# A change to a kernel

A Trainium2 kernel in raw Bass. Each change is traced through the code before it is run; then its result is given, and at the end why.

## The inputs

From the reference program:

~~~python
D_MODEL = 1024
BATCH = 1
SEQ = 256
DEPTH = 1
LRU_WIDTH = 1024
LRU_HEADS = 16
LRU_HEAD_DIM = LRU_WIDTH // LRU_HEADS
LRU_CONV = 4
LRU_C = 8.0
HYENA_WIDTH = 1024
HYENA_ORDER = 2
HYENA_CONV = 3
FILTER_EMB = 33
FILTER_BANDS = (FILTER_EMB - 1) // 2
FILTER_HIDDEN = 64
DECAY_FAST = 0.3
DECAY_SLOW = 1.5
DECAY_TARGET = 1e-2
N_BRANCHES = 2
IN_COLS = 2 * LRU_WIDTH + (HYENA_ORDER + 1) * HYENA_WIDTH + N_BRANCHES * D_MODEL
N_EXPERTS = 16
CAPACITY_FACTOR = 2
D_FF_EXPERT = 2 * D_MODEL
EPS = 1e-6
DEPTH_2 = 2
CHUNK = 64
N_MEM = 256
HEAD_DIM = 64
A_HEADS = 6
A_WIDTH = A_HEADS * HEAD_DIM
A_DECAY_LORA = 32
A_ICLR_LORA = 32
A_VRES_LORA = 32
A_GATE_LORA = 64
A_GN_EPS = 64e-5
A_PROJ = 3 * A_WIDTH + A_DECAY_LORA + A_ICLR_LORA + A_GATE_LORA
B_HEADS = 6
B_WIDTH = B_HEADS * HEAD_DIM
B_PREV_CHUNKS = 8
B_BAND = (B_PREV_CHUNKS + 1) * CHUNK
REL_MAX = 256
N_REL = CHUNK - 1 + REL_MAX + 1
C_GROUPS = 4
C_GROUP_DIM = 64
C_WIDTH = C_GROUPS * C_GROUP_DIM
X_HEADS = 4
def setup_inputs(seed=0):
    out = dict(first_inputs(seed))
    for name, value in second_inputs(seed + 1).items():
        if name != "x":
            out[name + "_2"] = value
    return out
def setup_inputs(seed=0):
    import zlib
    import numpy as np
    out = dict(_drawn_inputs(seed))
    spreads = {}
    factors = {'g_mix': 3.905,
     'lru_b_r': 8.0,
     'lru_b_i': 8.0,
     'conv_b_b': 8.0,
     'filt_b1': 5.806,
     'filt_b2': 2.816,
     'filt_freq': 8.0,
     'g_ffn': 3.399,
     'g_final': 4.459,
     'a_k_k_2': 8.0,
     'a_gn_b_2': 6.207,
     'b_q_gain_2': 5.756,
     'b_k_gain_2': 5.164,
     'norm_cross_2': 4.269,
     'norm_mem_2': 2.908,
     'x_q_gain_2': 4.378,
     'x_k_gain_2': 4.433}
    for name, (base, spread) in spreads.items():
        noise = np.random.default_rng([zlib.crc32(name.encode()), seed]).standard_normal(out[name].shape)
        drawn = base * np.exp(spread * noise) if base else spread * noise
        out[name] = __import__('jax').numpy.asarray(drawn.astype(out[name].dtype))
    for name, factor in factors.items():
        out[name] = (out[name] * factor).astype(out[name].dtype)
    return out
~~~

## The kernel

This version passes the check below. Parts that the changes do not touch are left out, as marked.

~~~python
import math
from contextlib import ExitStack
import numpy as np
import concourse.bass as bass
from concourse import mybir
F32 = mybir.dt.float32
F32R = mybir.dt.float32r
ALU = mybir.AluOpType
ACT = mybir.ActivationFunctionType
AXX = mybir.AxisListType.X
P = 128
T = 256
TT = T // P
# ... lines 14 to 22 left out
LAYERS = 2
FF = 2816
FSTEPS = FF // 256
AW = 384
HP = AW // P
# ... lines 28 to 30 left out
STATES = T // CH - 1
# ... lines 32 to 35 left out
    cols, at = {}, 0
# ... lines 37 to 47 left out
        cols[n] = at
# ... lines 49 to 51 left out
    cols, at = {}, 0
# ... lines 53 to 55 left out
        cols[n] = at
# ... lines 57 to 59 left out
    cols, n = constant_columns()
# ... lines 61 to 96 left out
    tt = np.linspace(0.0, 1.0, T, dtype=f4)[:, None]
# ... lines 98 to 100 left out
    lo, hi = math.log(1e-2) / 1.5, math.log(1e-2) / 0.3
# ... lines 102 to 104 left out
    plan = []
    for part, first, count in (("a_x", 0, 4), ("hy_v", 8, 4), ("hy_x1", 12, 4), ("hy_x2", 16, 4),
                               ("a_gate", 4, 4), ("gates", 20, 8)):
        plan += [(part, i, "w_in", first + i) for i in range(count)]
    for part in ("w_a_out", "w_b_out", "w_o"):
        plan += [(part, i, part, i) for i in range(4)]
    moe = len(plan)
    after = []
# ... lines 113 to 126 left out
class Banks:
    def __init__(self, plan, banks, sems, by_slot=()):
        self.banks, self.sems, self.reader, self.count, self.at = banks, sems, [], [], {}
        self.nth, made = {}, 0
        seen = {"act": 0, "dve": 0, "fa": 0, "seam": 0, None: 0}
        for g, (key, reader) in enumerate(plan):
# ... lines 133 to 138 left out
    def bank(self, key):
        return self.banks[self.at[key] % 4]
    def was_read(self, eng, key):
        g = self.at[key]
        eng.wait_ge(self.sems[self.reader[g]], self.count[g])
    def claim(self, pe, key):
        g = self.at[key]
        assert g == self.next, (key, g, self.next)
        self.next += 1
# ... lines 148 to 153 stand in the diff
                                ("a_gate", 4, "act"), ("gates", 8, "act"),
# ... lines 155 to 157 left out
    def ffn(l, which):
        for f in range(FSTEPS + 1):
            if f < FSTEPS:
                plan.extend(((which, l, "gu", f, tt), "dve") for tt in range(TT))
            if f:
# ... lines 163 to 170 stand in the diff
def pair_order():
# ... lines 172 to 182 left out
def small_plan():
    plan = []
    def add(reader, *key):
        plan.append((key, reader))
    add("act", "norm", "g_mix")
    for part in ("v", "x1"):
# ... lines 189 to 210 left out
    for tt in range(TT):
# ... lines 212 to 220 left out
    for l in range(LAYERS):
# ... lines 222 to 229 left out
        for tt in range(TT):
# ... lines 231 to 237 left out
        for tt in range(TT):
            add("dve", "k_tr", l, tt)
# ... lines 240 to 261 stand in the diff
                         ("P8", "act"), ("DT", "dve"), ("Q8", "dve"), ("rs", "dve"), ("TR", "act"), ("X1", "act"),
                         ("BV", "act"), ("Q32", "dve"), ("bonus", "dve"), ("WU", "act")):
# ... lines 264 to 272 stand in the diff
                add("dve", "M", l, tt, c)
# ... lines 274 to 279 stand in the diff
        seam(f"norm_cross{l}")
# ... lines 281 to 293 left out
def program(nc, A, out):
    ctx = ExitStack()
    with ctx:
        def sb(name, shape, dt=F32):
# ... lines 298 to 303 left out
        def S(name):
            if name not in sems:
                sems[name] = ctx.enter_context(nc.semaphore(name))
            return sems[name]
# ... lines 308 to 313 left out
        sq = sb("sq", [P, KD, T])
        rstd = sb("rstd", [P, T])
        tiny = sb("tiny", [P, 64])
# ... lines 317 to 319 left out
        (e_hi0, hi0), (e_hi1, hi1), (e_lo0, lo0), (e_lo1, lo1) = (
            shared(f"e_{n}", SLOT, [(n, [P, SLOT])]) for n in ("w_hi0", "w_hi1", "w_lo0", "w_lo1"))
        w_hi, w_lo = (hi0, hi1), (lo0, lo1)
        hx, h_cut = shared("hx", 2 * KD * T, [("h_cut", [P, 2, KD, T])])
        h_hi, h_lo = h_cut[:, 0, :, :], h_cut[:, 1, :, :]
        h = sq
        SCR = 96 * 256
        scr, halves = shared("scr", SCR, [("halves", [P, 2 * KD * T])])
        ctx.enter_context(nc.sbuf_tensor("scr_rest", [P, SCR - 2 * KD * T], F32))
        psd = [ctx.enter_context(nc.psum_tensor(f"psd{i}", [P, 512], F32)) for i in range(4)]
        psx = [ctx.enter_context(nc.psum_tensor(f"psx{i}", [P, 512], F32)) for i in range(4)]
        def at(kib, *shape, parts=P):
            n = math.prod(shape)
            v = scr[0:parts, int(kib * 256):int(kib * 256) + n]
            assert kib * 256 + n <= SCR
            names = " ".join("abcd"[:len(shape)])
            return v if len(shape) == 1 else v.rearrange(
                f"p ({names}) -> p {names}", **{k: s for k, s in zip("abcd", shape)})
        def pc(name, i=0, lo=0, hi=P):
            return par[lo:hi, PCOL[name] + i:PCOL[name] + i + 1]
        def cst(name, n):
            return con[:, CCOL[name]:CCOL[name] + n]
        ident, ones, bones = cst("ident", P), cst("ones", P), cst("bones", P)
        eps_col = con[:, CCOL["eps"]:CCOL["eps"] + 1]
        gneps_col = con[:, CCOL["gneps"]:CCOL["gneps"] + 1]
        plan, MOE, after = stream_plan()
        AFTER = MOE + EXPERTS * ESLOTS
        SN = {(k, i): n for n, (k, i, _, _) in enumerate(plan)}
        SN.update({(k, i): AFTER + n for n, (k, i, _, _) in enumerate(after)})
        dense_slots = [n for n in range(AFTER + len(after)) if not MOE <= n < AFTER]
        dense_at = {n: j for j, n in enumerate(dense_slots)}
# ... lines 351 to 360 left out
        d_read = {"act": S("dense_read_act"), "dve": S("dense_read_dve"), "fa": S("fa_cut")}
        x_read = {"act": S("small_read_act"), "dve": S("small_read_dve"), "seam": S("seam_read")}
        DB = Banks(dense_plan(), psd, d_read)
        XB = Banks(small_plan(), psx, x_read, [(which, l, 3) for l in range(LAYERS) for which in ("ffn1", "ffn2")])
        def slot_of(key):
            return SN[key if key in SN else (key, key[3])]
        def d_ready(eng, key):
            eng.wait_ge(slots_done, slot_of(key) + 1)
            return DB.bank(key)
# ... lines 370 to 375 stand in the diff
            after_seam.update({f"norm_ffn1{l}": (("ffn1", l, "gu", 0), 0), f"norm_mix{l}": (("mix_in", l), 0),
                               f"norm_cross{l}": (("x_q", l), 0), f"norm_ffn2{l}": (("ffn2", l, "gu", 0), 0)})
# ... lines 378 to 389 left out
            def upto(self, n, half=1):
                while self.next < 2 * len(dense_slots) and (dense_slots[self.next // 2], self.next % 2) <= (n, half):
                    j, h_ = divmod(self.next, 2)
                    if h_ == 0 and j >= 2 and dense_slots[j] >= AFTER > dense_slots[j - 2]:
                        self.eng.wait_ge(slots_done, FREE + ERING_CUT + 4)
                    elif h_ == 0 and j >= 2:
                        self.eng.wait_ge(slots_done, dense_slots[j - 2] + 1)
                    self.cut(j, dense_slots[j], h_)
                    self.next += 1
# ... lines 399 to 407 left out
        def m2(bank):
            return bank[:, :].rearrange("p (m t) -> p m t", m=2)
        def tri(bank, n=P):
            return bank[:, 0:HP * n].rearrange("p (q n) -> p q n", q=HP)
# ... lines 412 to 419 left out
        def hx_at(kib, *shape):
            n = math.prod(shape)
            names = " ".join("abcd"[:len(shape)])
            return hx[:, int(kib * 256):int(kib * 256) + n].rearrange(
                f"p ({names}) -> p {names}", **{k: s for k, s in zip("abcd", shape)})
# ... lines 425 to 448 left out
        kv = nc.dram_tensor("kv", (LAYERS, 8, P, 512), F32, kind="Internal").ap()
# ... lines 450 to 452 left out
        ycat, pb, ts = at(0, 8, T), at(8, NPB, T), at(29, 10, T)
# ... lines 454 to 465 stand in the diff
        yc2, spread = sq[:, 0:2, :].rearrange("p a t -> p (a t)")[:, 0:AW], at(90, 6, 64)
        sqf = sq[:, :, :].rearrange("p a t -> p (a t)")
        bonus_in, bonus_out = pb[:, 9:12, :], pb[:, 12:15, :]
# ... lines 469 to 477 stand in the diff
        mn_hi, mn_lo = mn_cut[:, 0, :, :], mn_cut[:, 1, :, :]
# ... lines 479 to 483 left out
        x_rows = x[:, :, :].rearrange("p a t -> p (a t)").rearrange("p (t d) -> p t d", t=TT)
# ... lines 485 to 498 left out
        def _(pe):
            def done(ins):
                ins.then_inc(x_done, 1)
# ... lines 502 to 888 left out
            for l in range(LAYERS):
# ... lines 890 to 958 left out
                for k in range(KD):
                    c = slice(k * P, (k + 1) * P)
                    mm = three(b[:, 0, :], [w_hi[j % 2][:, c], w_lo[j % 2][:, c]],
# ... lines 962 to 1014 stand in the diff
                        src = {"a": al, "b": be, "k": kt, "v": ts[:, 6:9, :]}[x_]
                        if tt == 0 and x_ == "v":
                            pe.wait_ge(S("v_made"), l + 1)
                        elif tt == 0:
                            pe.wait_ge(S("rw_scaled"), 4 * l + "abk".index(x_) + 1)
                        b = XB.claim(pe, ("rw_tr", l, tt, x_))
                        for q in range(HP):
                            mm = pe.transpose(tri(b)[:, q, :], src[:, q, tt * P:(tt + 1) * P], ident)
                        done(mm)
# ... lines 1024 to 1060 left out
                def mix_out_part(tt, ks, flag, first=False, last=False):
# ... lines 1062 to 1064 left out
                    for k in ks:
                        slot, kh = mix_slots[1 - k // 4]
                        w = pair_cut(slot)
                        rest_cut(slot)
# ... lines 1069 to 1076 stand in the diff
                                w(p)
                            b = XB.claim(pe, (name, l, tt, p))
# ... lines 1079 to 1097 left out
                    pair("A", al, be)
# ... lines 1099 to 1107 stand in the diff
                    mats("P4T", "P2", mat("P2T"))
# ... lines 1109 to 1135 stand in the diff
                    wu = MATS["WU"]
# ... lines 1137 to 1171 left out
                    def from_chunks():
                        for w in after("DT"):
                            w(0)
                            w(1)
                        b = XB.claim(pe, ("Y", l, tt))
                        for q in range(HP):
                            for p in range(2):
                                pe.matmul(tri(b)[rows[p], q, :], wu[p][:, q, 64:128], MATS["CT"][p][:, q, :],
                                          start=(q == 0), stop=False, skip_group_check=True)
                            for p in range(2):
                                pe.matmul(tri(b)[rows[p], q, :], vh[q][p], MATS["DT"][p][:, q, :], start=False,
                                          stop=False, skip_group_check=True)
                        return b
                    for c in range(4 - tt):
                        XB.was_read(pe, ("M", l, tt, c))
                    if tt == 0:
# ... lines 1188 to 1193 stand in the diff
                            mm = from_state(b, g)
# ... lines 1195 to 1287 left out
        def _(act):
            def read(ins):
                ins.then_inc(x_read["act"], 1)
            def copy(o, i):
                return act.activation(o, i, ACT.Copy)
# ... lines 1293 to 1594 left out
            for l in range(LAYERS):
# ... lines 1596 to 1610 left out
                for i in range(11):
# ... lines 1612 to 1631 left out
                    if i == 8:
# ... lines 1633 to 1639 left out
                        act.activation(e3, be[:, :, :], ACT.Exp, scale=-rate).then_inc(S("decay_exp"), 1)
                        act.activation(e2, kt[:, :, :], ACT.Exp, scale=rate).then_inc(S("decay_exp"), 1)
                        act.activation(e1, kt[:, :, :], ACT.Exp, scale=-rate).then_inc(S("decay_exp"), 1)
                    if i == 9 and l:
                        for n in range(2):
# ... lines 1645 to 1677 stand in the diff
                        read(copy(ab[:, :, 0:64], tri(b).rearrange("p q (h n) -> p (q h) n", h=2)))
                    elif x_ == "k":
                        read(copy(km[:, :, :], tri(b)))
                    else:
                        read(copy(v_tm[:, tt, :], b[:, 0:AW]))
                def from_chunks(tt):
                    b = x_ready(act, "Y", l, tt)
                    read(copy(yy[:, :, tt * P:(tt + 1) * P], tri(b)))
                def gn_square(tt):
                    act.wait_ge(S("y_mean"), 2 * l + tt + 1)
                    act.activation(yc2.rearrange("p (q t) -> p q t", q=HP), yy[:, :, tt * P:(tt + 1) * P],
                                   ACT.Square).then_inc(S("yc_sq"), 1)
                def gn_root(tt):
# ... lines 1691 to 1705 stand in the diff
                                ab_p = ab[:, :, :].rearrange("p (q h) n -> p q h n", h=2)
# ... lines 1707 to 1722 stand in the diff
                    copy(h_hi[:, 0:3, tok], ycat[:, 0:3, tok]).then_inc(S("mix_hi"), 1)
# ... lines 1724 to 1757 left out
        def _(dve):
            def read(ins):
                ins.then_inc(x_read["dve"], 1)
            def dread(ins):
                ins.then_inc(d_read["dve"], 1)
            def tt_(o, a, b, op):
                return dve.tensor_tensor(o, a, b, op)
# ... lines 1765 to 1789 left out
            def norm(g, dst=None, src=None, halves_=(h_hi, h_lo), within=None, mid=None):
# ... lines 1791 to 1795 left out
                for i in range(5):
                    if i < 4:
                        for k in (2 * i, 2 * i + 1):
                            ins = dve.scalar_tensor_tensor(out=dst[:, k, :], in0=src[:, k, :], scalar=pc(g, k),
# ... lines 1800 to 1808 left out
            def seam_lo(g, i, hi, lo):
# ... lines 1810 to 1812 left out
                for c in range(4):
                    ins = dve.scalar_tensor_tensor(out=lo[:, c, :], in0=b[:, c * P:(c + 1) * P], scalar=pc(g, 4 * (i // 2) + c),
# ... lines 1815 to 2241 left out
            for l in range(LAYERS):
# ... lines 2243 to 2265 left out
                for i in range(10):
# ... lines 2267 to 2305 left out
                    if i == 9:
                        for tt in range(TT):
                            b, tok = tri(x_ready(dve, "k_tr", l, tt)), slice(tt * P, (tt + 1) * P)
                            read(dve.scalar_tensor_tensor(out=pb[:, 13:16, tok], in0=pb[:, 13:16, tok], scalar=gain,
                                                          in1=b, op0=ALU.mult, op1=ALU.mult))
                        dve.drain().then_inc(S("qk_ready"), 1)
                        dve.wait_ge(S("decay_exp"), 3 * l + 1)
                        dve.scalar_tensor_tensor(out=al[:, :, :], in0=kk, scalar=-1.0, in1=e3, op0=ALU.mult,
                                                 op1=ALU.mult).then_inc(S("rw_scaled"), 1)
# ... lines 2315 to 2348 stand in the diff
                def masked(tt, name, n=64):
                    for p in range(2):
                        b = tri(x_ready(dve, name, l, tt, p), n)
# ... lines 2352 to 2364 stand in the diff
                    end = (g + 1) * CH - 1
                    dread(tt_(Xs[:, g, :, :], b, e1[:, :, end:end + 1].broadcast_to([P, HP, 64]), ALU.mult))
                def gn_centre(tt):
                    tok = slice(tt * P, (tt + 1) * P)
# ... lines 2369 to 2379 left out
                def gn_finish(tt):
                    tok = slice(tt * P, (tt + 1) * P)
# ... lines 2382 to 2389 left out
                def bonus():
                    for i in range(2):
                        b, m = m2(x_ready(dve, "bonus", l, 0, i)), 2 - i
                        two = slice(2 * i, 2 * i + m)
                        read(tt_(bonus_out[:, two, :], b[:, 0:m, :], v_[:, two, :], ALU.mult))
                    dve.drain()
# ... lines 2396 to 2404 left out
                for tt in range(TT):
                    tok = slice(tt * P, (tt + 1) * P)
                    b = tri(x_ready(dve, "rw_tr", l, tt, "b"))
                    read(dve.tensor_copy(bm[:, :, :], b))
                    masked(tt, "A")
# ... lines 2410 to 2456 stand in the diff
                gn_finish(1)
                mix_lo(1).then_inc(S("mix_cat"), 1)
                def evict(part, slots, i):
                    half, tt = divmod(i, 2)
                    if (part, half) == ("mix_rows", 0):
                        dve.wait_ge(slots_done, slot_of(((slots, l), 1)) + 1)
# ... lines 2463 to 2503 left out
        def _(pool):
# ... lines 2505 to 2543 left out
            for l in range(LAYERS):
# ... lines 2545 to 2551 left out
                v_, vf = ts[:, 6:9, :], v_first
                pool.wait_ge(S("ts_made"), l + 1)
                if l:
# ... lines 2555 to 2561 stand in the diff
                    pool.tensor_copy(vf, v_)
                pool.drain().then_inc(S("v_made"), 1)
# ... lines 2564 to 2711 left out
        "mix_out": np.stack([tiles(w) for w in a["w_out_2"]]),
# ... lines 2713 to 2719 left out
    for which in ("ffn1", "ffn2"):
# ... lines 2721 to 2732 left out
~~~

## The check

Each version is built for the chip and then run in the instruction-level simulator with its race detector on. The run must end, and the outputs must be finite and agree with the reference within bounds. A version can fail by a data race, a semaphore race, a deadlock, NaN or inf, wrong values, a read of memory that it has not written, or a refusal by the build. The simulator fills memory that was never written with NaN and refuses most reads of bytes that still belong to an earlier tile. The race detector takes semaphore waits and drains, with what follows from them, as order. Queue order serves between TensorE's matmuls and transposes, except in the row-tile case below; on another engine it does not order a compute instruction's write after an earlier compute instruction's read, whatever the distance. It also counts as data races, when nothing orders them, two engines on one PSUM bank and 32-partition quadrant, reads included; two matmuls from different row tiles of one tiling mode into one bank and quadrant; and two Pool instructions in which different Q7 cores both read or both write the same 16 partitions, the cores being counted from each operand's start partition. A wait on an engine's compute instruction covers its earlier compute instructions. Most reads of SBUF or PSUM bytes last written under another tensor's name are refused, padding included.

## Change 1, to the kernel above

~~~diff
--- before.py
+++ after.py
@@ -148,6 +148,13 @@
         if g >= 4 and self.reader[g - 4]:
             pe.wait_ge(self.sems[self.reader[g - 4]], self.count[g - 4])
         return self.banks[g % 4]
+def attention_banks(early):
+    if early:
+        return [("av_tr", 0, "act"), ("av_tr", 1, "act"), ("score", 0, "dve"), ("score", 1, "dve"), ("score", 2, "dve"),
+                ("prob_tr", 0, "act"), ("score", 3, "dve"), ("prob_tr", 1, "act"), ("score", 4, "dve"),
+                ("prob_tr", 2, "act"), ("score", 5, "dve"), ("prob_tr", 3, "act")]
+    return [("prob_tr", 4, "act"), ("prob_tr", 5, "act"), ("att", 0, "act"), ("att", 1, "act"), ("att", 2, "act"),
+            ("pool", 0, "act"), ("att_share", 0, "dve"), ("att_share", 1, "dve")]
 def dense_plan():
     plan = []
     for part, count, reader in (("a_x", 4, "dve"), ("hy_v", 4, "dve"), ("hy_x1", 4, "dve"), ("hy_x2", 4, "dve"),
@@ -163,8 +170,12 @@
                 plan.append(((which, l, "tr", f - 1), "fa"))
     for l in range(LAYERS):
         ffn(l, "ffn1")
-        for part, count, reader in (("mix_in", 11, "dve"), ("state", STATES, "dve"), ("mix_rows", 4, "dve"),
-                                    ("x_q", 4, "dve"), ("x_rows", 4, "dve")):
+        plan += [((("mix_in", l), i), "dve") for i in range(11)]
+        plan += [((part, l, i), reader) for part, i, reader in attention_banks(True)]
+        plan += [((("state", l), i), "dve") for i in range(4)]
+        plan += [((part, l, i), reader) for part, i, reader in attention_banks(False)]
+        plan += [((("state", l), i), "dve") for i in range(4, STATES)]
+        for part, count, reader in (("mix_rows", 4, "dve"), ("x_q", 4, "dve"), ("x_rows", 4, "dve")):
             plan += [(((part, l), i), reader) for i in range(count)]
         ffn(l, "ffn2")
     return plan
@@ -240,22 +251,10 @@
         if l:
             for i in range(2):
                 add("act", "vup", l, i)
-        add("act", "av_tr", l, 0)
-        add("act", "av_tr", l, 1)
-        for step in range(8):
-            if step < 6:
-                add("dve", "score", l, step)
-            if step > 1:
-                add("act", "prob_tr", l, step - 2)
-        for q in range(HP):
-            add("act", "att", l, q)
-        add("act", "pool", l)
-        for tt in range(TT):
-            add("dve", "att_share", l, tt)
         def turned(tt, names):
             for x in names:
                 add("dve" if x == "b" else "act", "rw_tr", l, tt, x)
-        turned(0, "abkv")
+        turned(0, "ab")
         for tt in range(TT):
             for x, r in (("A", "dve"), ("AT", "dve"), ("mean", "dve"), ("P2", "act"), ("P2T", "act"), ("BT", "dve"),
                          ("Q2", "dve"), ("P4", "act"), ("P4T", "act"), ("var", "act"), ("CT", "dve"), ("Q4", "dve"),
@@ -264,9 +263,11 @@
                 if x in ("mean", "var", "rs"):
                     if tt:
                         add(r, x, l, 0)
-                elif x != "bonus" or tt == 0:
+                elif x != "bonus":
                     for p in range(2):
                         add(r, x, l, tt, p)
+                if x == "AT" and tt == 0:
+                    turned(0, "kv")
             if tt == 0:
                 turned(1, "a")
             for c in range(4 - tt):
@@ -274,6 +275,8 @@
             add("dve", "R", l, tt)
             if tt == 0:
                 turned(1, "bkv")
+                for i in range(2):
+                    add("dve", "bonus", l, 0, i)
             add("act", "Y", l, tt)
         for x, r in (("mean", "dve"), ("var", "act"), ("rs", "dve")):
             add(r, x, l, 1)
@@ -370,6 +373,14 @@
         def x_ready(eng, *key):
             eng.wait_ge(x_done, XB.nth[key])
             return XB.bank(key)
+        ATTENTION = {}
+        for l in range(LAYERS):
+            for early in (True, False):
+                for part, i, _ in attention_banks(early):
+                    ATTENTION[part, l, i] = len(ATTENTION) + 1
+        def a_ready(eng, *key):
+            eng.wait_ge(S("attention_done"), ATTENTION[key])
+            return DB.bank(key)
         PAIRS = pair_order()
         after_seam = {}
         for l in range(LAYERS):
@@ -454,12 +465,12 @@
         al, rt, be, kt = at(39, HP, T), at(42, HP, T), at(45, HP, T), at(48, HP, T)
         rq, rkq, rkk = tiny[:, 52:64], tiny[:, 40:64], tiny[:, 12:24]
         v_tm, ab, bm, km = hx_at(8, TT, AW), at(85.5, 6, P), at(51, HP, P), at(57, HP, P)
-        MATS = {n: [at(63 + 1.5 * (2 * i + p), HP, P) for p in range(2)] for i, n in enumerate(
+        late_mats = {n: [at(63 + 1.5 * (2 * i + p), HP, P) for p in range(2)] for i, n in enumerate(
             ("CT", "DT", "WU"))}
-        MATS.update({n: [at(72 + 0.75 * (2 * i + p), HP, 64) for p in range(2)] for i, n in enumerate(
+        square_mats = ({n: [at(72 + 0.75 * (2 * i + p), HP, 64) for p in range(2)] for i, n in enumerate(
             ("A", "AT", "Aoff", "BT", "Q", "P2", "P2T", "P4", "P4T"))})
         e1, e2, e3, yy = pb[:, 0:3, :], pb[:, 3:6, :], pb[:, 6:9, :], pb[:, 18:21, :]
-        kk, kk_squares, aa, v_gate = (at(72 + 3 * i, HP, T) for i in range(4))
+        kk, kk_squares, aa = (at(72 + 3 * i, HP, T) for i in range(3))
         kk_spread, k_spread = (at(84 + 3 * i, TT, 6, 64) for i in range(2))
         gg = ycat[:, 0:3, :]
         MT, RT = hx_at(0, 4, HP, 64), at(88.5, HP, P)
@@ -469,9 +480,35 @@
         Xs = sqf[:, 704:704 + STATES * 192].rearrange("p (c q n) -> p c q n", c=STATES, q=HP)
         lora_up = at(91, AW)
         lo = ts[:, 9, :]
-        rbias, prob = at(63, 6, 384), at(72, 6, 384)
-        probT = at(81, 6, 3, P)
-        share = sq[:, 0:3, :].rearrange("p a t -> p (a t)").rearrange("p (t h n) -> p t h n", t=TT, h=6)
+        rbias = at(63, 6, 384)
+        probT = [hx_at(kib, 3, P) for kib in (3, 4.5, 6, 11, 12.5, 14)]
+        def split_of(l, i):
+            j = dense_at[SN[(("mix_in", l), i)]] % 2
+            return (e_hi0, e_hi1)[j], (e_lo0, e_lo1)[j]
+        def shaped(tile, word, *shape):
+            n = math.prod(shape)
+            names = " ".join("abcd"[:len(shape)])
+            v = tile[:, word:word + n]
+            return v if len(shape) == 1 else v.rearrange(
+                f"p ({names}) -> p {names}", **{k: s for k, s in zip("abcd", shape)})
+        def prob_of(l, hd):
+            hi, lo = split_of(l, 9)
+            return shaped(hi, 384 * hd, 384) if hd < 5 else shaped(lo, 0, 384)
+        def v_gate_of(l):
+            return shaped(split_of(l, 9)[1], 384, HP, T)
+        def v_att_of(l):
+            return shaped(split_of(l, 9)[1], 1152, TT, AW)
+        def share_of(l):
+            return shaped(split_of(l, 10)[1], 768, TT, 6, 64)
+        def mats_of(l, tt):
+            m = dict(square_mats)
+            if tt:
+                m.update(late_mats)
+            else:
+                hi, lo = split_of(l, 10)
+                m.update({n: [shaped(hi, 384 * (2 * i + p), HP, P) for p in range(2)] for i, n in enumerate(("CT", "DT"))})
+                m["WU"] = [shaped(lo, 384 * p, HP, P) for p in range(2)]
+            return m
         up, wa, wb = at(52.75, 2, 16 + T), at(54.875, 2, 16 + T), at(59, 2, 16 + T)
         poolw = at(90, 2, P)
         mn_cut = halves[:, :].rearrange("p (h k t) -> p h k t", h=2, k=KD)
@@ -962,53 +999,54 @@
                                h_cut[:, :, k, :], k == 0, k == KD - 1)
                 mm.then_inc(slots_done, 1)
                 DB.was_read(pe, key)
-                for tt in range(TT):
-                    b = XB.claim(pe, ("av_tr", l, tt))
+                def a_done(mm):
+                    mm.then_inc(S("attention_done"), 1)
+                def values_turned(tt):
+                    b = DB.claim(pe, ("av_tr", l, tt))
                     for q in range(HP):
                         mm = pe.transpose(tri(b)[:, q, :], pb[:, 16 + q, tt * P:(tt + 1) * P], ident)
-                    done(mm)
-                pe.wait_ge(S("qk_ready"), l + 1)
+                    a_done(mm)
                 def score(hd):
                     r = 64 * (hd % 2)
-                    b = XB.claim(pe, ("score", l, hd))
+                    b = DB.claim(pe, ("score", l, hd))
                     for it, (lo_, hi_) in enumerate(((0, P), (P, AW))):
                         mm = pe.matmul(b[:, lo_:hi_], pb[r:r + 64, 10 + hd // 2, it * P:(it + 1) * P],
                                        pb[r:r + 64, 13 + hd // 2, 0:hi_ - lo_], start=True, stop=True)
-                    done(mm)
+                    a_done(mm)
                 def prob_back(hd):
+                    b = DB.claim(pe, ("prob_tr", l, hd))
                     pe.wait_ge(S("score_exp"), 6 * l + hd + 1)
-                    b = XB.claim(pe, ("prob_tr", l, hd))
                     for j in range(3):
-                        mm = pe.transpose(tri(b)[:, j, :], prob[:, hd, j * P:(j + 1) * P], ident)
-                    done(mm)
-                for step in range(8):
-                    if step < 6:
-                        score(step)
-                    if step > 1:
-                        prob_back(step - 2)
-                for q in range(HP):
-                    b = XB.claim(pe, ("att", l, q))
-                    XB.was_read(pe, ("prob_tr", l, 2 * q + 1))
+                        mm = pe.transpose(tri(b)[:, j, :], prob_of(l, hd)[:, j * P:(j + 1) * P], ident)
+                    a_done(mm)
+                def attended(q):
+                    b = DB.claim(pe, ("att", l, q))
+                    DB.was_read(pe, ("prob_tr", l, 2 * q + 1))
                     for cols, tt, j, first, last in ((slice(0, P), 0, 0, True, True), (slice(P, T), 0, 1, True, False),
                                                      (slice(P, T), 1, 2, False, True)):
                         for p in range(2):
                             hd = 2 * q + p
-                            mm = pe.matmul(b[64 * p:64 * p + 64, cols], v_tm[:, tt, hd * 64:hd * 64 + 64],
-                                           probT[:, hd, j, :], start=first, stop=last)
-                    done(mm)
-                b = m2(XB.claim(pe, ("pool", l)))
-                pe.wait_ge(S("pooled"), l + 1)
-                pe.wait_ge(S(f"att_in{l}"), 32)
-                for m in range(2):
-                    mm = pe.matmul(b[:, m, :], poolw[:, m, :], up[:, m, 16:16 + T], start=True, stop=True)
-                done(mm)
-                pe.wait_ge(S("share"), l + 1)
+                            mm = pe.matmul(b[64 * p:64 * p + 64, cols], v_att_of(l)[:, tt, hd * 64:hd * 64 + 64],
+                                           probT[hd][:, j, :], start=first, stop=last)
+                    a_done(mm)
+                def pooled():
+                    b = m2(DB.claim(pe, ("pool", l, 0)))
+                    pe.wait_ge(S("pooled"), l + 1)
+                    pe.wait_ge(S(f"att_in{l}"), 32)
+                    for m in range(2):
+                        mm = pe.matmul(b[:, m, :], poolw[:, m, :], up[:, m, 16:16 + T], start=True, stop=True)
+                    a_done(mm)
+                def shares():
+                    for tt in range(TT):
+                        b = tri(DB.claim(pe, ("att_share", l, tt)))
+                        if tt == 0:
+                            pe.wait_ge(S("share"), l + 1)
+                        for q in range(HP):
+                            mm = pe.transpose(b[:, q, :], share_of(l)[:, tt, 2 * q:2 * q + 2, :].rearrange("p h n -> p (h n)"),
+                                              ident)
+                        a_done(mm)
                 for tt in range(TT):
-                    b = tri(XB.claim(pe, ("att_share", l, tt)))
-                    for q in range(HP):
-                        mm = pe.transpose(b[:, q, :], share[:, tt, 2 * q:2 * q + 2, :].rearrange("p h n -> p (h n)"),
-                                          ident)
-                    done(mm)
+                    values_turned(tt)
                 rows = [slice(64 * p, 64 * p + 64) for p in range(2)]
                 def turned(tt, names):
                     for x_ in names:
@@ -1069,8 +1107,11 @@
                         mm = three_rows(paired(b[:, :]), h_cut[:, :, k, tt * P:(tt + 1) * P], [v[:, k - 4 * kh, :, :] for v in w],
                                         first and k == ks[0], last and k == ks[-1])
                     return mm
-                turned(0, "abkv")
+                turned(0, "ab")
+                pe.wait_ge(S("qk_ready"), l + 1)
+                score(0)
                 for tt in range(TT):
+                    MATS = mats_of(l, tt)
                     def mats(name, lhs, rhs, n=64, wait=()):
                         for p in range(2):
                             for w in wait:
@@ -1099,9 +1140,14 @@
                     pair("AT", be, al)
                     if tt:
                         gn_mean(0)
+                    else:
+                        score(1)
+                        turned(0, "kv")
                     mats("P2", "AT", mat("A"), wait=after("A", "AT"))
                     mats("P2T", "A", mat("AT"))
                     pair("BT", kt, al)
+                    if tt == 0:
+                        score(2)
                     mats("Q2", "P2", mat("Q"),
                          wait=after("P2") + [lambda p: pe.wait_ge(S("q_begun"), 4 * l + 2 * tt + p + 1)])
                     mats("P4", "P2T", mat("P2"), wait=after("P2T"))
@@ -1109,27 +1155,31 @@
                     if tt:
                         gn_var(0)
                     if tt == 0:
+                        prob_back(0)
+                        score(3)
                         pe.wait_ge(S("rw_scaled"), 4 * l + 4)
                     pair("CT", be, rt, P)
                     mats("Q4", "P4", mat("Q"), wait=after("P4", "Q2"))
                     mats("P8", "P4T", mat("P4"), wait=after("P4T"))
+                    if tt == 0:
+                        prob_back(1)
                     pair("DT", kt, rt, P)
+                    if tt == 0:
+                        score(4)
                     mats("Q8", "P2", mat("Q"), wait=after("P8", "Q4"))
                     if tt:
                         gn_scale(0)
                     mats("TR", "Q", lambda p, q: cst("ident64", 64), wait=after("Q8"))
                     mats("X1", "Aoff", mat("Q"))
+                    if tt == 0:
+                        prob_back(2)
+                        score(5)
                     XB.was_read(pe, ("rw_tr", l, tt, "v"))
                     mats("BV", "BT", lambda p, q: v_tm[:, tt, (2 * q + p) * 64:(2 * q + p) * 64 + 64],
                          wait=after("BT"))
                     mats("Q32", "P2T", mat("P4"), wait=after("TR", "X1"))
                     if tt == 0:
-                        pe.wait_ge(S("rk_ready"), l + 1)
-                        for i in range(2):
-                            b = m2(XB.claim(pe, ("bonus", l, 0, i)))
-                            for m in range(2 if i == 0 else 1):
-                                mm = pe.matmul(b[:, m, :], bones, bonus_in[:, 2 * i + m, :], start=True, stop=True)
-                            done(mm)
+                        prob_back(3)
                     mats("WU", "Q", lambda p, q: ab[:, 2 * q + p, :], n=P, wait=after("Q32", "BV"))
                     if tt == 0:
                         turned(1, "a")
@@ -1188,6 +1238,18 @@
                         for g, name in ((1, "b"), (2, "k"), (3, "v")):
                             turned(1, name)
                             state_step(g)
+                            if g < 3:
+                                prob_back(3 + g)
+                        for q in range(HP):
+                            attended(q)
+                        pooled()
+                        shares()
+                        pe.wait_ge(S("rk_ready"), l + 1)
+                        for i in range(2):
+                            b = m2(XB.claim(pe, ("bonus", l, 0, i)))
+                            for m in range(2 if i == 0 else 1):
+                                mm = pe.matmul(b[:, m, :], bones, bonus_in[:, 2 * i + m, :], start=True, stop=True)
+                            done(mm)
                         b = from_chunks()
                         XB.was_read(pe, ("R", l, 0))
                         for g in (1, 2, 3):
@@ -1645,33 +1707,32 @@
                             b = m2(x_ready(act, "vup", l, n))
                             for m in range(2 if n == 0 else 1):
                                 j = 2 * n + m
-                                ins = act.activation(v_gate[:, j, :], b[:, m, :], ACT.Sigmoid, bias=pc("a_v0", j))
+                                ins = act.activation(v_gate_of(l)[:, j, :], b[:, m, :], ACT.Sigmoid, bias=pc("a_v0", j))
                             read(ins)
-                for tt in range(TT):
-                    b = x_ready(act, "av_tr", l, tt)
-                    read(copy(v_tm[:, tt, :], b[:, 0:AW]))
+                def a_read(ins):
+                    ins.then_inc(d_read["act"], 1)
                 def score_exp(hd):
                     act.wait_ge(S("score_max"), 6 * l + hd + 1)
                     for it, (lo_, hi_) in enumerate(((0, P), (P, AW))):
                         j = 2 * hd + it
-                        act.activation(prob[:, hd, lo_:hi_], prob[:, hd, lo_:hi_], ACT.Exp, scale=-1.0,
+                        act.activation(prob_of(l, hd)[:, lo_:hi_], prob_of(l, hd)[:, lo_:hi_], ACT.Exp, scale=-1.0,
                                        bias=tiny[:, 24 + j:25 + j], accum_out=tiny[:, 12 + j:13 + j])
                     act.drain().then_inc(S("score_exp"), 1)
-                if l:
-                    act.wait_ge(S("v_made"), l + 1)
-                for step in range(8):
-                    if step < 6:
-                        score_exp(step)
-                    if step > 1:
-                        b = x_ready(act, "prob_tr", l, step - 2)
-                        read(copy(probT[:, step - 2, :, :], tri(b)))
-                for q in range(HP):
-                    b = x_ready(act, "att", l, q)
-                    read(copy(ycat[:, 3 + q, :], b[:, 0:T]))
-                b = m2(x_ready(act, "pool", l))
-                for m in range(2):
-                    ins = act.activation(ycat[:, 6 + m, :], b[:, m, :], ACT.Copy, scale=pc(f"c_pool_scale{l}", m))
-                read(ins)
+                def prob_kept(hd):
+                    a_read(copy(probT[hd][:, :, :], tri(a_ready(act, "prob_tr", l, hd))))
+                def attention_kept():
+                    for q in range(HP):
+                        b = a_ready(act, "att", l, q)
+                        a_read(copy(ycat[:, 3 + q, :], b[:, 0:T]))
+                    b = m2(a_ready(act, "pool", l, 0))
+                    for m in range(2):
+                        ins = act.activation(ycat[:, 6 + m, :], b[:, m, :], ACT.Copy, scale=pc(f"c_pool_scale{l}", m))
+                    a_read(ins)
+                    act.wait_ge(S("att_scaled"), l + 1)
+                    copy(h_hi[:, 3:8, :], ycat[:, 3:8, :]).then_inc(S("mix_rest_hi"), 1)
+                for tt in range(TT):
+                    b = a_ready(act, "av_tr", l, tt)
+                    a_read(copy(v_att_of(l)[:, tt, :], b[:, 0:AW]))
                 def turned(tt, x_):
                     b = x_ready(act, "rw_tr", l, tt, x_)
                     if x_ == "a":
@@ -1691,15 +1752,10 @@
                     b = x_ready(act, "var", l, tt)
                     read(act.activation(tiny[:, 6 * tt:6 * tt + 6], b[:, 0:6], ACT.Sqrt, bias=gneps_col,
                                         scale=1.0 / 64))
-                for x_ in "akv":
-                    turned(0, x_)
-                for tt in range(TT):
-                    for name, dst in (("P2", "P2"), ("P2T", "P2T"), ("P4", "P4"), ("P4T", "P4T"), ("P8", "P2"),
-                                      ("TR", "P2T"), ("X1", "P4"), ("BV", None), ("WU", "WU")):
-                        if tt and name == "P4":
-                            gn_square(0)
-                        if tt and name == "P8":
-                            gn_root(0)
+                def solved(tt, *names):
+                    MATS = mats_of(l, tt)
+                    for name in names:
+                        dst = {"P8": "P2", "TR": "P2T", "X1": "P4"}.get(name, name)
                         for p in range(2):
                             b = x_ready(act, name, l, tt, p)
                             if name == "BV":
@@ -1707,16 +1763,39 @@
                                 read(copy(ab_p[:, :, p, 64:128], tri(b, 64)))
                             else:
                                 read(copy(MATS[dst][p][:, :, :], tri(b, P if name == "WU" else 64)))
-                        if tt == 0 and name == "P4T":
-                            copy(h_hi[:, 3:8, :], ycat[:, 3:8, :]).then_inc(S("mix_rest_hi"), 1)
-                    if tt == 0:
-                        turned(1, "a")
-                        cutter.upto(slot_of((("mix_out", l), 0)))
-                        turned(1, "k")
-                        turned(1, "v")
-                    from_chunks(tt)
-                    if tt == 0:
-                        cutter.upto(slot_of((("mix_out", l), 1)))
+                for x_ in "akv":
+                    turned(0, x_)
+                solved(0, "P2", "P2T")
+                score_exp(0)
+                solved(0, "P4", "P4T")
+                prob_kept(0)
+                score_exp(1)
+                solved(0, "P8")
+                prob_kept(1)
+                score_exp(2)
+                solved(0, "TR", "X1")
+                prob_kept(2)
+                solved(0, "BV")
+                score_exp(3)
+                prob_kept(3)
+                solved(0, "WU")
+                turned(1, "a")
+                score_exp(4)
+                score_exp(5)
+                turned(1, "k")
+                prob_kept(4)
+                turned(1, "v")
+                prob_kept(5)
+                attention_kept()
+                cutter.upto(slot_of((("mix_out", l), 0)))
+                from_chunks(0)
+                cutter.upto(slot_of((("mix_out", l), 1)))
+                solved(1, "P2", "P2T")
+                gn_square(0)
+                solved(1, "P4", "P4T")
+                gn_root(0)
+                solved(1, "P8", "TR", "X1", "BV", "WU")
+                from_chunks(1)
                 def mix_hi(tt):
                     tok = slice(tt * P, (tt + 1) * P)
                     act.wait_ge(S("mix_made"), 2 * l + tt + 1)
@@ -2315,34 +2394,37 @@
                         dve.wait_ge(S("decay_exp"), 3 * l + 2)
                         tt_(be[:, :, :], aa, e2, ALU.mult).then_inc(S("rw_scaled"), 1)
                 project(10)
+                dve.wait_ge(S("decay_exp"), 3 * l + 3)
+                tt_(kt[:, :, :], k_, e2, ALU.mult).then_inc(S("rw_scaled"), 1)
+                tt_(rt[:, :, :], r_, e1, ALU.mult).then_inc(S("rw_scaled"), 1)
                 dve.wait_ge(S(f"att_in{l}"), 32)
-                for hd in range(6):
-                    b = x_ready(dve, "score", l, hd)
+                def scored(hd):
+                    b, prob = a_ready(dve, "score", l, hd), prob_of(l, hd)
                     for it, (lo_, hi_) in enumerate(((0, P), (P, AW))):
                         j = 2 * hd + it
-                        ins = dve.scalar_tensor_tensor(out=prob[:, hd, lo_:hi_], in0=b[:, lo_:hi_],
+                        ins = dve.scalar_tensor_tensor(out=prob[:, lo_:hi_], in0=b[:, lo_:hi_],
                                                        scalar=rq[:, j:j + 1], in1=rbias[:, hd, lo_:hi_],
                                                        op0=ALU.mult, op1=ALU.subtract)
-                    read(ins)
+                    dread(ins)
                     dve.drain()
                     for it, (lo_, hi_) in enumerate(((0, P), (P, AW))):
                         j = 24 + 2 * hd + it
-                        dve.tensor_reduce(tiny[:, j:j + 1], prob[:, hd, lo_:hi_], AXX, ALU.min)
+                        dve.tensor_reduce(tiny[:, j:j + 1], prob[:, lo_:hi_], AXX, ALU.min)
                     dve.drain().then_inc(S("score_max"), 1)
-                dve.wait_ge(S("decay_exp"), 3 * l + 3)
-                tt_(kt[:, :, :], k_, e2, ALU.mult).then_inc(S("rw_scaled"), 1)
-                dve.wait_ge(S("score_exp"), 6 * l + 6)
-                dve.reciprocal(tiny[:, 12:24], tiny[:, 12:24])
-                dve.drain()
-                for tt in range(TT):
-                    ins = dve.tensor_copy(share[:, tt, :, :],
-                                          tiny[:, 12 + tt:24:2].unsqueeze(2).broadcast_to([P, 6, 64]))
-                ins.then_inc(S("share"), 1)
-                tt_(rt[:, :, :], r_, e1, ALU.mult).then_inc(S("rw_scaled"), 1)
-                XB.was_read(dve, ("att", l, 2))
-                for tt in range(TT):
-                    b, tok = tri(x_ready(dve, "att_share", l, tt)), slice(tt * P, (tt + 1) * P)
-                    read(tt_(ycat[:, 3:6, tok], b, ycat[:, 3:6, tok], ALU.mult))
+                def shares_spread():
+                    dve.wait_ge(S("score_exp"), 6 * l + 6)
+                    dve.reciprocal(tiny[:, 12:24], tiny[:, 12:24])
+                    dve.drain()
+                    for tt in range(TT):
+                        ins = dve.tensor_copy(share_of(l)[:, tt, :, :],
+                                              tiny[:, 12 + tt:24:2].unsqueeze(2).broadcast_to([P, 6, 64]))
+                    ins.then_inc(S("share"), 1)
+                def attention_scaled():
+                    DB.was_read(dve, ("att", l, 2))
+                    for tt in range(TT):
+                        b, tok = tri(a_ready(dve, "att_share", l, tt)), slice(tt * P, (tt + 1) * P)
+                        dread(tt_(ycat[:, 3:6, tok], b, ycat[:, 3:6, tok], ALU.mult))
+                    dve.drain().then_inc(S("att_scaled"), 1)
                 rows = [slice(64 * p, 64 * p + 64) for p in range(2)]
                 def mask(name, n=64):
                     return cst(name, n).unsqueeze(1).broadcast_to([P, HP, n])
@@ -2352,13 +2434,13 @@
                         for dst, mk in {"A": (("Aoff", "off32"), ("A", "low16")), "AT": (("AT", "up16"),),
                                         "BT": (("BT", "up32"),), "CT": (("CT", "upi32"),),
                                         "DT": (("DT", "upi32"),)}[name]:
-                            ins = tt_(MATS[dst][p], b, mask(mk, n), ALU.mult)
+                            ins = tt_(mats_of(l, tt)[dst][p], b, mask(mk, n), ALU.mult)
                         read(ins)
                 def add_to_q(tt, name):
                     dve.drain()
                     for p in range(2):
                         b = tri(x_ready(dve, name, l, tt, p), 64)
-                        read(tt_(MATS["Q"][p], b, MATS["Q"][p], ALU.add))
+                        read(tt_(square_mats["Q"][p], b, square_mats["Q"][p], ALU.add))
                 def state(g):
                     dve.wait_ge(S("state_sum"), STATES * l + g + 1)
                     b = tri(DB.bank((("state", l), g)), 64)
@@ -2410,47 +2492,62 @@
                     masked(tt, "AT")
                     dve.drain()
                     for p in range(2):
-                        tt_(MATS["Q"][p], MATS["AT"][p], mask("ident64"), ALU.add).then_inc(S("q_begun"), 1)
+                        tt_(square_mats["Q"][p], square_mats["AT"][p], mask("ident64"), ALU.add).then_inc(S("q_begun"), 1)
                     if tt:
                         gn_centre(0)
+                    else:
+                        scored(0)
                     masked(tt, "BT")
                     add_to_q(tt, "Q2")
                     if tt:
                         cutter.upto(mo0, 0)
+                    else:
+                        scored(1)
                     masked(tt, "CT", P)
-                    if tt == 0:
-                        for j in range(HP):
-                            ins = dve.scalar_tensor_tensor(out=bonus_in[:, j, :], in0=r_[:, j, :],
-                                                           scalar=pc(f"a_r_k{l}", j), in1=k_[:, j, :], op0=ALU.mult,
-                                                           op1=ALU.mult)
-                        ins.then_inc(S("rk_ready"), 1)
                     add_to_q(tt, "Q4")
                     if tt:
                         gn_spread(0)
                         cutter.upto(mo0, 1)
+                    else:
+                        scored(2)
                     masked(tt, "DT", P)
                     add_to_q(tt, "Q8")
                     if tt:
                         gn_finish(0)
                         cutter.upto(mo1, 0)
                     else:
-                        dve.wait_ge(S("mix_rest_hi"), l + 1)
-                        tt_(h_lo[:, 3:8, :], ycat[:, 3:8, :], h_hi[:, 3:8, :].bitcast(F32),
-                            ALU.subtract).then_inc(S("mix_rest"), 1)
+                        scored(3)
+                        scored(4)
                     add_to_q(tt, "Q32")
                     if tt:
                         cutter.upto(mo1, 1)
                     else:
-                        bonus()
+                        scored(5)
+                        for j in range(HP):
+                            ins = dve.scalar_tensor_tensor(out=bonus_in[:, j, :], in0=r_[:, j, :],
+                                                           scalar=pc(f"a_r_k{l}", j), in1=k_[:, j, :], op0=ALU.mult,
+                                                           op1=ALU.mult)
+                        ins.then_inc(S("rk_ready"), 1)
                     for c in range(4 - tt):
                         b = tri(x_ready(dve, "M", l, tt, c), 64)
                         read(tt_(MT[:, c, :, :], b, mask("ident64"), ALU.add))
                     b = tri(x_ready(dve, "R", l, tt))
                     read(tt_(RT[:, :, :], b, rt[:, :, tok], ALU.add))
-                    for g in range(4 * tt, min(4 * tt + 4, STATES)):
-                        state(g)
                     if tt == 0:
+                        dve.wait_ge(S("pooled"), l + 1)
+                        state(0)
+                        shares_spread()
+                        for g in range(1, 4):
+                            state(g)
+                        attention_scaled()
+                        bonus()
                         bonus_gated()
+                        dve.wait_ge(S("mix_rest_hi"), l + 1)
+                        tt_(h_lo[:, 3:8, :], ycat[:, 3:8, :], h_hi[:, 3:8, :].bitcast(F32),
+                            ALU.subtract).then_inc(S("mix_rest"), 1)
+                    else:
+                        for g in range(4, STATES):
+                            state(g)
                 gn_centre(1)
                 mix_lo(0)
                 gn_spread(1)
@@ -2555,7 +2652,7 @@
                     pool.tensor_tensor(vf, vf, v_, ALU.subtract)
                     pool.drain()
                     XB.was_read(pool, ("vup", l, 1))
-                    pool.tensor_tensor(vf, vf, v_gate, ALU.mult)
+                    pool.tensor_tensor(vf, vf, v_gate_of(l), ALU.mult)
                     pool.drain()
                     pool.tensor_tensor(v_, v_, vf, ALU.add)
                 else:
~~~

### Trace

1. The diff in order.
 - `attention_banks` and `dense_plan`: attention keys move from `psx` to `psd`.
 - `small_plan`: attention is removed, `turned(0, ...)` is split, and both `bonus` keys go after `turned(1, "bkv")`.
 - `ATTENTION`/`a_ready`: new semaphore `attention_done`.
 - Layout: `probT` in `hx`; `prob`, `v_gate`, `v_att`, `share` and the first tile's CT/DT/WU in the weight-cut tiles.
 - PE: scores and `prob_back` are interleaved with the solve; attention and bonus run before `from_chunks`.
 - ACT: `solved`, `prob_kept`, `attention_kept`.
 - DVE: `scored(...)` is interleaved, `rt` comes earlier, and bonus comes after the states.
 - Pool: reads `v_gate_of(l)`.

2. Dense claims, since `claim` asserts plan order. The early list is av0, av1, s0, s1, s2, p0, s3, p1, s4, p2, s5, p3. PE issues av0, av1, `score(0)`, `score(1)`, `score(2)`, `prob_back(0)`, `score(3)`, `prob_back(1)`, `score(4)`, `prob_back(2)`, `score(5)`, `prob_back(3)`. These match. Then come states 0..3, p4, p5, att 0..2, pool, shares 0..1. `state_step(g)` runs for g = 1..3 with `prob_back(4)` and `prob_back(5)` between. Would a claim inside `state_step` break the assertion? Its lines are left out. There is no `state_step(0)` in the printed loop, so state 0 is opened earlier. Claiming all four there agrees with the plan, and nothing printed contradicts it.

3. Dense reader counts. DVE plan order is s0..s5, state 0..3, share 0, share 1, state 4... DVE code runs `scored(0..5)`, `state(0)`, `shares_spread`, states 1..3, `attention_scaled`. ACT plan order is av0, av1, p0..p5, att 0..2, pool, and the code has the same order. Both counts agree.

4. Is there a wait cycle in the interleaving?
 - First trip: `prob_back(0)` needs `score_exp` 6l+1. ACT gives it after P2T, and DVE gives `score_max` 6l+1 before BT. PE issued `score(0)` before pair A.
 - Middle: `prob_back(2)` needs 6l+3. ACT runs `score_exp(2)` after P8, and DVE runs `scored(2)` after Q4, with P8 and Q4 both issued earlier by PE.
 - Last: `prob_back(5)` needs 6l+6. `scored(5)` follows Q32, and `score_exp(5)` precedes ACT's `turned(1, "k")`.
 - p4 takes state 0's bank, and DVE reads that before `shares_spread`.
 - `attention_scaled` needs the shares, which need `share`; ACT's `att_scaled` wait follows. PE needs nothing from ACT in between.
 No cycle appears here.

5. Bytes in `hx`. `MT` fills 0 to 3 KiB, `probT[0..2]` 3 to 7.5, `v_tm` 8 to 11, `probT[3..5]` 11 to 15.5. `h_hi[:, 3:8, :]` covers 3 to 8 and is written after `att_scaled`. That follows the share transposes, which PE issues after the attention matmuls. `h_lo[:, 3:8, :]` covers 11 to 16 and waits for `mix_rest_hi`. This closes.

6. Cut tiles. `prob_of` puts five heads in hi (1920 words) and one in lo. In lo, `v_gate` is 384..1151 and `v_att` 1152..1919. CT/DT take 1536 words of the slot-10 hi tile; WU takes 0..767 of lo and `share` 768..1535. None overlap. ACT cuts the first mix_out slot after `attention_kept()` and the second after `from_chunks(0)`. The order of the `vup` matmuls against the slot-9 matmuls is in lines left out.

7. `rw_scaled`: al, be, kt, rt still give four increments in that order, before `pair("CT", ...)` waits for 4l+4. Closed.

8. Small plan around the moved bonus. After `R` of tile 0 the keys are b, k, v, bonus 0, bonus 1, Y. With b at index n, k is n+1, v n+2, bonus 0 n+3, bonus 1 n+4. So bonus 1 takes b's bank, and its claim waits for `self.count[n]` on `small_read_dve`. PE claims in this order: `turned(1, name)` for b, k, v, then the two bonuses, then `from_chunks()`. The assertion is met.

9. When does DVE read b of tile 1? The line is `b = tri(x_ready(dve, "rw_tr", l, tt, "b"))`, followed by `read(dve.tensor_copy(bm[:, :, :], b))`, at the head of the tt = 1 trip. `bonus()` now sits at the tail of the tt = 0 trip, ahead of it. Does this deadlock, with bonus 1 waiting for b and b behind bonus 1?

10. The counts decide that. Let R be DVE read c. The plan gives b c+1, bonus 0 c+2, bonus 1 c+3 (k and v are ACT's). DVE's actual increments after R are bonus 0 making c+1, bonus 1 making c+2, and b making c+3. Bonus 0's claim needs only R, since n+3-4 = n-1, so it proceeds. DVE reads it and the semaphore reaches c+1. PE's wait for b's count is thereby met by bonus 0's read. There is no deadlock, but the guard is void: PE writes bonus 1 into the bank still holding transposed b. The constructor's counting lines are left out; a per-reader count in plan order is what `seen` and the shared `read` increments imply.

11. What DVE then gets. Bonus 1 has `m` in range(1), so it writes columns 0..255 with `start=True`. DVE later copies `tri(b)`, columns 0..383, into `bm`. Columns 0..255 are bonus sums and 256..383 are true b. So pairs q = 0 and most of q = 1 (columns 128..255, all of it) are wrong in `bm` for tile 1. The values are finite.

12. Would the race detector object first? DVE's read of b comes after its own `x_ready` for bonus 1, so the overwrite is ordered before it. The two PE writes are in TensorE order; the Trainium skill's PSUM page states that matmuls complete in program order. The next claim on this bank is index n+8 (AT 0 of tile 1), which waits for c+3, reached only after b is copied. A 1 at n+7 waits for c+2, after both bonus reads. No unordered pair arises, and all increments come from one engine in fixed order, so no semaphore race either.

13. Does `bm` matter? It is the token-major b of the second 128 tokens, beside `km`, `v_tm` and `ab`, the natural operand of the M and state products of chunks 4 to 6. Those consumers are in lines left out, but the copy has no other purpose. The recurrence of the second half is therefore computed from wrong operands in both layers.

14. Weighing. The bank overwrite happens on every schedule, because DVE cannot reach the b copy before both bonuses. It is silent to order checks, and the data are finite. The unseen `vup` and `state_step` lines are only possible faults. The forecast is a completed run whose outputs disagree with the reference.

Verdict before the run: it gives wrong values (chance of passing: 6 in 100).

### Result

The version failed with a data race.

~~~text
RaceCondition: Single-core race (core 0)
READ(scr) without proper synchronization with prior op WRITE(scr) which is Activation instruction #556, but this READ is only synchronized with Activation instructions through #555.
Prior Instruction I-12788 : ACT Activation wait:S[attention_done]>=18 out=[dt.float32@scr_set+1536:[[24576, 128], [1, 256]]] in=[dt.float32@psd1_set:[[512, 128], [1, 256]], 0, dt.float32@par_set+261:[[373, 128], [1, 1]], 0] func=ActivationFunctionType.Copy 
Current Instruction I-12791 : ACT Activation wait:S[att_scaled]>=1 out=[dt.float32r@h_cut_set+768:[[4096, 128], [1, 1280]]] in=[dt.float32@scr_set+768:[[24576, 128], [1, 1280]], 0, 1, 0] func=ActivationFunctionType.Copy  update:S[mix_rest_hi]++1
~~~

## Why change 1 failed

Another version passed the same check. Against the failing version:

~~~diff
--- before.py
+++ after.py
@@ -1728,6 +1728,7 @@
                     for m in range(2):
                         ins = act.activation(ycat[:, 6 + m, :], b[:, m, :], ACT.Copy, scale=pc(f"c_pool_scale{l}", m))
                     a_read(ins)
+                    act.drain()
                     act.wait_ge(S("att_scaled"), l + 1)
                     copy(h_hi[:, 3:8, :], ycat[:, 3:8, :]).then_inc(S("mix_rest_hi"), 1)
                 for tt in range(TT):
~~~

In `attention_kept`, ACT copies the three `att` banks to `ycat[:, 3 + q, :]`. It then writes `ycat[:, 6 + m, :]` for the pool, waits for `att_scaled`, and reads `ycat[:, 3:8, :]` into `h_hi`.

I-12788 writes at word 1536 = 6·256, so it is the m = 0 pool copy. Its wait for 18 fits layer 0: 12 early keys, two `prob_tr`, three `att`, then `pool`. I-12791 reads 1280 words from 768, which is blocks 3 to 7.

Its only link back to ACT runs through DVE. `attention_scaled` does `DB.was_read(dve, ("att", l, 2))`, which covers ACT up to that copy (likely #555). The pool copies come after it, and nothing before `att_scaled` waits for their increment. The message applies the rule that ACT queue order does not order a read after an earlier write.

The added `act.drain()` orders both pool copies before the read. This is a real cure.

Earlier, `rw_tr` 0 `b` stood four keys after `pool`. Its claim waited for the pool read, and ACT's `x_ready` for P4T carried that order to the copy.

Chip harm is unclear. The Trainium skill's VectorE page measures stale same-engine reads without a wait, on ScalarE only for an accumulator output used as scale. Here a long cross-engine wait intervenes. Not run.

The trace in hindsight. Step 5 went wrong. It wrote "This closes" after checking the `h_hi` write against the attention matmuls, and never asked who last wrote each block that the copy reads. The key that `DB.was_read(dve, ("att", l, 2))` waits for stands before `pool` in `attention_banks(False)`. That shows `att_scaled` cannot cover `ycat[:, 6 + m, :]`.

Step 4's "PE needs nothing from ACT in between" is false. `attended` waits for `prob_tr` reads, and the share claims wait for `att` 0 and 1. ACT gives these before waiting for `att_scaled`, so there is still no cycle.

Steps 10, 11, 13 and 14 made the bonus overwrite certain. The passing version keeps the same `bonus` and `b` order and passed, so wrong values outside the bounds are refuted. The printed lines do show the order mismatch, but the counts rested on an inferred constructor. Whether `bm` is altered within tolerance is not settled. Step 14 also forecast a completed run and left only the unseen `vup` and `state_step` lines as other possible faults; both are false, since the run stopped on a race whose lines are printed in the diff. Step 11's "most of q = 1" is a slip: columns 128..255 are all of q = 1.

To carry over. When a copy on ACT is moved behind a semaphore from another engine, list the last writer of every block it reads, including ACT's own writes, and check that the semaphore's chain or another wait starts after each one, or, for ACT's own writes, that an `act.drain()` stands between. Bank-reuse claims that gave this order before may no longer lie between them.
